# A change to a kernel

A Trainium2 kernel in raw Bass. Each change is traced through the code before it is run; then its result is given, and at the end why.

## The inputs

From the reference program:

~~~python
D_MODEL = 1024
BATCH = 1
SEQ = 512
DEPTH = 1
CHUNK = 64
N_MEM = 256
EPS = 1e-6
A_HEADS = 16
A_KV_HEADS = 2
A_HEAD_DIM = 64
A_GROUP = A_HEADS // A_KV_HEADS
WINDOW = 128
WIN_CHUNKS = WINDOW // CHUNK
KEY_SPAN = WIN_CHUNKS * CHUNK
REL_BUCKETS = 32
REL_MAX_DIST = WINDOW
X_HEADS = 4
X_HEAD_DIM = 128
POOL_WINDOWS = (2, 4, 8, 16)
POOL_GROUPS = len(POOL_WINDOWS)
POOL_GROUP_DIM = 128
POOL_WIDTH = POOL_GROUPS * POOL_GROUP_DIM
N_BRANCH = 3
D_FF = -(-8 * D_MODEL // 768) * 256
A_Q = A_HEADS * A_HEAD_DIM
A_KV = A_KV_HEADS * A_HEAD_DIM
X_Q = X_HEADS * X_HEAD_DIM
IN_COLS = A_Q + 2 * A_KV + X_Q + POOL_WIDTH + N_BRANCH * D_MODEL
kernel_name = "hybrid_swa_sink_pool_memxattn_block"
_drawn_inputs = setup_inputs
def setup_inputs(seed: int = 0) -> dict:
    key = jax.random.key(seed)
    ks = jax.random.split(key, 24)
    f32 = jnp.float32
    def nrm(k, shape, fan_in):
        return jax.random.normal(k, shape, f32) * (fan_in ** -0.5)
    def gain(k, shape):
        return jnp.ones(shape, f32) + 0.02 * jax.random.normal(k, shape, f32)
    L = DEPTH
    return {
        "x": jax.random.normal(ks[0], (BATCH, SEQ, D_MODEL), f32),
        "mem": jax.random.normal(ks[1], (BATCH, N_MEM, D_MODEL), f32),
        "norm_mix_pre": gain(ks[2], (L, D_MODEL)),
        "norm_mix_post": gain(ks[3], (L, D_MODEL)),
        "norm_mem": gain(ks[4], (L, D_MODEL)),
        "w_in": nrm(ks[5], (L, D_MODEL, IN_COLS), D_MODEL),
        "rel_bias": 0.1 * jax.random.normal(ks[6], (REL_BUCKETS, A_HEADS), f32),
        "attn_sinks": 0.5 * jax.random.normal(ks[7], (L, A_HEADS), f32),
        "w_mem_kv": nrm(ks[8], (L, D_MODEL, 2 * X_Q), D_MODEL),
        "w_pool_map": nrm(ks[9], (L, POOL_GROUPS, POOL_GROUP_DIM, POOL_GROUP_DIM), POOL_GROUP_DIM),
        "pool_scale": gain(ks[10], (L, POOL_WIDTH)),
        "w_branch_a": nrm(ks[11], (L, A_Q, D_MODEL), A_Q),
        "w_branch_x": nrm(ks[12], (L, X_Q, D_MODEL), X_Q),
        "w_branch_p": nrm(ks[13], (L, POOL_WIDTH, D_MODEL), POOL_WIDTH),
        "w_out": nrm(ks[14], (L, D_MODEL, D_MODEL), D_MODEL),
        "norm_ffn_pre": gain(ks[15], (L, D_MODEL)),
        "norm_ffn_post": gain(ks[16], (L, D_MODEL)),
        "w_ffn_gate": nrm(ks[17], (L, D_MODEL, D_FF), D_MODEL),
        "w_ffn_up": nrm(ks[18], (L, D_MODEL, D_FF), D_MODEL),
        "w_ffn_down": nrm(ks[19], (L, D_FF, D_MODEL), D_FF),
    }
def setup_inputs(seed=0):
    import zlib
    import numpy as np
    out = dict(_drawn_inputs(seed))
    spreads = {}
    factors = {'norm_mix_pre': 3.073,
     'norm_mix_post': 3.653,
     'norm_mem': 8.0,
     'rel_bias': 14.997,
     'attn_sinks': 64.0,
     'pool_scale': 9.841,
     'norm_ffn_pre': 3.447,
     'norm_ffn_post': 51.976}
    for name, (base, spread) in spreads.items():
        noise = np.random.default_rng([zlib.crc32(name.encode()), seed]).standard_normal(out[name].shape)
        drawn = base * np.exp(spread * noise) if base else spread * noise
        out[name] = __import__('jax').numpy.asarray(drawn.astype(out[name].dtype))
    for name, factor in factors.items():
        out[name] = (out[name] * factor).astype(out[name].dtype)
    return out
~~~

## The kernel

This version passes the check below. Parts that the changes do not touch are left out, as marked.

~~~python
import math
from contextlib import ExitStack
import numpy as np
import concourse.bass as bass
from concourse import mybir
F32 = mybir.dt.float32
F32R = mybir.dt.float32r
BF16 = mybir.dt.bfloat16
ALU = mybir.AluOpType
ACT = mybir.ActivationFunctionType
AX_X = mybir.AxisListType.X
P = 128
SEQ, D, N_MEM = 512, 1024, 256
TT, MT, KT = SEQ // P, N_MEM // P, D // P
# ... lines 15 to 18 left out
X_HEADS = 4
POOL_WINDOWS = (2, 4, 8, 16)
PAD = 16
D_FF = 2816
FT = D_FF // P
EPS = 1e-6
# ... lines 25 to 32 left out
A_UNITS = GROUPS * NC_
# ... lines 34 to 38 left out
TAIL = 8
# ... lines 40 to 65 left out
    for c, at in ((1, n - 2), (0, n - 6)):
# ... lines 67 to 71 left out
def encoder_block(nc, x, mem, g_mix_pre, g_mix_post, g_mem, w_in, rel_bias, sinks, w_mem_kv, w_pool_map,
# ... lines 73 to 79 left out
    at_stream = {g: n for n, g in enumerate(stream)}
# ... lines 81 to 86 left out
    def ap(t, offset, pattern):
        return bass.AP(t.tensor, t.offset + offset, pattern)
    def row_bcast(v, n=D):
        return ap(v, 0, [[0, P], [1, n]])
    BASE = 16512
    def sb(name, kb, shape, dt=F32):
        return nc.alloc_sbuf_tensor_at(name, shape, dt, offset=BASE + int(kb * KB))
    raw = [sb(f"raw{i}", 8 * i, [P, 2, 1024]) for i in range(2)]
    narrow_at = [16, 24, 32, 196]
    w_hi = [sb(f"w_hi{i}", a, [P, 8, P], F32R) for i, a in enumerate(narrow_at)]
# ... lines 97 to 102 stand in the diff
    bias = sb("bias", 104.5, [P, GROUPS, 4, KEYS])
    mv = sb("mv", 108.5, [P, MT, X_HEADS, P])
# ... lines 105 to 107 left out
    vT = sb("vT", 118.5, [P, CHUNK + SEQ])
    mrg_hi, mrg_lo = sb("mrg_hi", 96, [P, KT, SEQ], F32R), sb("mrg_lo", 112, [P, KT, SEQ], F32R)
    oa_hi, oa_lo = sb("oa_hi", 128, [P, 8, SEQ], F32R), sb("oa_lo", 144, [P, 8, SEQ], F32R)
# ... lines 111 to 119 stand in the diff
    rel_row = sb("rel_row", 180, [A_HEADS, 192])
    bias_back = sb("bias_back", 184, [P, GROUPS, 4, KEYS])
# ... lines 122 to 125 left out
    part = sb("part", 200, [P, SEQ])
    out_at = [40, 48, 56, 64, 72, 80, 88, 196]
    wo_hi = [sb(f"wo_hi{k}", a, [P, D], F32R) for k, a in enumerate(out_at)]
    wo_lo = [sb(f"wo_lo{k}", a + 4, [P, D], F32R) for k, a in enumerate(out_at)]
# ... lines 130 to 137 stand in the diff
    down_at = [188, 16, 24, 32, 196, 148, 156, 164, 172]
    ND = len(down_at)
    wd_hi = [sb(f"wd_hi{k}", a, [P, D], F32R) for k, a in enumerate(down_at)]
    wd_lo = [sb(f"wd_lo{k}", a + 4, [P, D], F32R) for k, a in enumerate(down_at)]
# ... lines 142 to 159 stand in the diff
    neg_max = [small(f"neg_max{i}", [P, 4]) for i in range(2)]
    sink_gap = [small(f"sink_gap{i}", [P, 4]) for i in range(2)]
    row_sum = [small(f"row_sum{i}", [P, 4]) for i in range(2)]
    denom = [small(f"denom{i}", [P, 4]) for i in range(2)]
    inv_denom = [small(f"inv_denom{i}", [P, 4]) for i in range(2)]
# ... lines 165 to 170 stand in the diff
            return pair[i // 2][:, i % 2, :]
        def row_banks(t):
            return pair[PAIR_OF[t]][:, :, :].rearrange("p a b -> p (a b)")
        def row_bank(t, h):
            return bk(2 * PAIR_OF[t] + h)
        scores = pair[2]
        def sem(name):
            return ctx.enter_context(nc.semaphore(name))
        raw_in = [sem(f"raw_in{i}") for i in range(2)]
        mem_loaded = [sem(f"mem_loaded{i}") for i in range(MT)]
        x_loaded = [sem(f"x_loaded{i}") for i in range(TT)]
        x_again = [sem(f"x_again{i}") for i in range(TT)]
# ... lines 183 to 201 stand in the diff
        w_mem_v = w_mem_kv.rearrange("(k p) n -> p k n", p=P)
        gate_v, up_v = (w.rearrange("(k p) n -> p k n", p=P) for w in (w_gate, w_up))
# ... lines 204 to 239 left out
        def wait_split_free(eng, s):
            kind, n = stream[s]
            if kind == "step" and n >= 3:
                eng.wait_ge(tile_full, step_end[n - 3])
            elif kind == "out" and n < 4:
                eng.wait_ge(tile_full, tile_no[("gate", 23)] + 1)
            elif kind == "out":
                eng.wait_ge(tile_full, len(tiles))
                eng.wait_ge(mrg_split, KT)
            elif kind == "ffn" and n < 3:
                eng.wait_ge(tile_full, len(tiles))
            elif kind == "ffn" and n == 3:
                eng.wait_ge(out_full, TT)
# ... lines 253 to 259 stand in the diff
                eng.wait_ge(ffn_full, 2 * FT)
            elif kind == "down":
                eng.wait_ge(down_used, n - ND + 1)
        def split_hi(eng, s):
            if s % 2 == 0:
                eng.wait_ge(raw_in[s // 2 % 2], 32 * (s // 4 + 1))
            wait_split_free(eng, s)
            eng.activation(split_at(s)[0], raw_view(s), ACT.Copy).then_inc(weights_hi, 1)
        def split_lo(eng, s):
            eng.wait_ge(weights_hi, s + 1)
            hi, lo = split_at(s)
            eng.tensor_tensor(lo, raw_view(s), hi.bitcast(F32), ALU.subtract).then_inc(weights_split, 1)
# ... lines 272 to 277 left out
        def o_at(u, hi):
            kind, a, b = unit_of(u)
            if kind == "a":
                return (oa_hi if hi else oa_lo)[:, 4 * a:4 * a + 4, CHUNK * b:CHUNK * b + CHUNK]
            return (ox_hi if hi else ox_lo)[:, a, 2 * P * b:2 * P * b + 2 * P]
# ... lines 283 to 291 stand in the diff
        E_MEM, E_X = 2 * MT, 2 * MT + 2 * TT
        E_MV, E_V = E_X + 2, E_X + 4
        block = ctx.enter_context(nc.Block())
        @block.sync
        def _(sp):
            chunks = len(stream) // 2
            def load_chunk(c):
                if c >= 2:
                    sp.wait_ge(weights_split, 2 * c - 2)
                for h, src in enumerate(chunk_halves(stream[2 * c])):
                    dst = raw[c % 2][:, h, :]
                    if len(src.shape) == 3:
                        dst = dst.rearrange("p (k n) -> p k n", k=4)
                    sp.dma_start(dst, src).then_inc(raw_in[c % 2], 16)
# ... lines 306 to 315 stand in the diff
            for half in range(2):
                for g in range(GROUPS):
                    for pr in range(4):
                        head = 8 * g + 4 * (pr % 2) + pr // 2 + 2 * half
                        sp.dma_start(bias_back[64 * half:64 * half + 64, g, pr, :],
# ... lines 321 to 345 stand in the diff
            pool.wait_ge(pool_chain, 1)
            pool.affine_select(out=ident[:, :], in_=ident[:, :], compare_op=ALU.not_equal, fill=1.0, base=0,
                               pattern=[[-1, P]], channel_multiplier=1).then_inc(consts_ready, 1)
            pool.memset(k_dup[:, :, 0:CHUNK], 0.0).then_inc(pads_ready, 1)
            pool.memset(vT[:, 0:CHUNK], 0.0).then_inc(pads_ready, 1)
            pool.wait_ge(consts_ready, PAD + 2)
            chain = [1]
            def link(ins):
                chain[0] += 1
# ... lines 355 to 362 stand in the diff
                inverse_rms(n)
            pool.wait_ge(rows_turned, E_V)
            for i in range(4):
                pool.memset(pooled[i][:, 0:PAD], 0.0).then_inc(pads_ready, 1)
            pool.wait_ge(pads_ready, 6)
            for g, w in enumerate(POOL_WINDOWS):
                src = pooled[g % 2]
# ... lines 370 to 380 left out
                pool.tensor_tensor(diff[:, PAD:], diff[:, PAD:], src[:, PAD:], ALU.subtract).then_inc(pool_diff_ready, 1)
            for n in range(NORM_MIX, NORM_MIX + 3 * TT):
                inverse_rms(n)
        def diff_at(g):
# ... lines 385 to 404 stand in the diff
                    act.wait_ge(o_full, u)
                act.activation(probsT[:, :, :], as4(bk(6)), ACT.Copy).then_inc(probsT_ready, 1)
            def exps(u):
# ... lines 408 to 410 left out
                if kind == "a":
                    for i in range(4):
                        act.activation(pr[:, i, :], pr[:, i, :], ACT.Exp, bias=neg_max[u % 2][:, i:i + 1],
                                       accum_out=row_sum[u % 2][:, i:i + 1])
                    act.activation(sink_gap[u % 2][:, :], sink_gap[u % 2][:, :], ACT.Exp).then_inc(exps_done, 1)
                else:
                    act.wait_ge(probs_turned, u - 1)
                    flat = pr[:, :, :].rearrange("p (t m) k -> p t (m k)", t=2)
                    for i in range(2):
                        ins = act.activation(flat[:, i, :], scores[:, i, 0:N_MEM], ACT.Exp,
                                             bias=neg_max[u % 2][:, i:i + 1], scale=X_SCALE,
                                             accum_out=row_sum[u % 2][:, i:i + 1])
# ... lines 423 to 426 left out
            def take(t):
                kind, i = t
                n = tile_no[t]
                src = bk(n % 4)
                act.wait_ge(tile_full, n + 1)
                if kind == "mem":
                    dst = mk[:, i, :] if i < X_HEADS else mvT[:, i - X_HEADS, :]
# ... lines 434 to 448 left out
                elif kind == "pin":
# ... lines 450 to 452 left out
                    act.activation(pooled[i % 2][:, PAD:], src, ACT.Copy).then_inc(tile_copied, 1)
                elif kind == "gate":
                    if i >= 12:
                        act.wait_ge(mrg_split, 2 * (i // 6) - 2)
                    act.activation(gates[:, i % 12, :], src, ACT.Copy).then_inc(tile_copied, 1)
                elif kind == "map":
                    act.activation(op_hi[:, i, :], src, ACT.Copy, scale=scale_p[:, i:i + 1]).then_inc(map_hi_done, 1)
# ... lines 460 to 465 left out
            def merged_hi(j):
                act.wait_ge(mixed_ready, j + 1)
# ... lines 468 to 484 stand in the diff
                    merged_hi(steps[s - 2][0][1])
                while done < stream_upto(s):
                    split_hi(act, done)
# ... lines 488 to 500 left out
                    sigmoids(steps[s][0][1])
            for j in (KT - 2, KT - 1):
# ... lines 503 to 511 stand in the diff
                done += 1
            for t in range(TT):
# ... lines 514 to 522 stand in the diff
            split_hi(act, done)
            done += 1
            h2_hi(TT - 1)
            for e in range(2 * FT):
# ... lines 527 to 530 left out
                if i < 2:
                    if f >= 1:
                        act.wait_ge(prod_ready, 2 * f - 1 + i)
                    act.activation(silu[i][:, :], bk(i), ACT.Silu).then_inc(silu_ready, 1)
                else:
                    n = 2 * f + i - 2
                    act.wait_ge(prod_ready, n + 1)
                    act.activation(f_hi[:, n, :], prod[i - 2][:, :], ACT.Copy).then_inc(f_hi_done, 1)
            while done < len(stream):
# ... lines 540 to 547 stand in the diff
            def link(ins):
# ... lines 549 to 559 stand in the diff
                ins = dve.tensor_copy(rel_row[:, a:b], relT[:, bucket:bucket + 1].to_broadcast([A_HEADS, b - a]))
# ... lines 561 to 574 stand in the diff
                dve.wait_ge(scores_full, u + 1)
                if kind == "a":
                    if u == 0:
# ... lines 578 to 581 left out
                        dve.wait_ge(smalls_loaded, 16 * 4)
                    if u >= 2:
                        dve.wait_ge(probs_turned, u - 1)
                    dve.scalar_tensor_tensor(out=pr[:, :, :].rearrange("p (a b) k -> p a b k", a=2),
# ... lines 586 to 588 left out
                                             op0=ALU.mult, op1=ALU.add).then_inc(scores_read, 1)
# ... lines 590 to 622 left out
            def merge(t):
# ... lines 624 to 631 left out
                dst = mixed[j % 2] if kind == "a" else part
                dve.tensor_tensor(dst[:, :], bk(n % 4), gate, ALU.mult).then_inc(tile_merged, 1)
                dve.wait_ge(tile_merged, merged_no[t])
                if kind != "a":
                    ins = dve.tensor_tensor(mixed[j % 2][:, :], mixed[j % 2][:, :], part[:, :], ALU.add)
# ... lines 637 to 640 left out
            def merged_lo(j):
                dve.wait_ge(mrg_hi_done, j + 1)
# ... lines 643 to 655 stand in the diff
                if 0 <= u - 2 < UNITS:
                    o_lo(u - 2)
# ... lines 658 to 660 left out
                    maxima(u)
                while done < stream_upto(s):
# ... lines 663 to 669 stand in the diff
                            map_lo(t[1])
# ... lines 671 to 676 stand in the diff
                    for e in range(E_X, E_V):
                        dve.wait_ge(rows_turned, e + 1)
                        if e < E_MV:
                            dst = mv[:, e - E_X, :, :]
                        else:
                            dst = v_c[:, 4 * (e - E_MV):4 * (e - E_MV) + 4, :]
                        dve.tensor_copy(dst, as4(bk(4 + e % 4))).then_inc(turned_split, 1)
                if 0 <= u < UNITS:
                    normalise(u)
            for t in steps[NS - 1]:
# ... lines 687 to 703 stand in the diff
                done += 1
# ... lines 705 to 725 stand in the diff
                dve.wait_ge(ffn_full, e + 1)
                if i >= 2:
                    n = 2 * f + i - 2
                    dve.wait_ge(silu_ready, n + 1)
                    dve.tensor_tensor(prod[i - 2][:, :], silu[i - 2][:, :], bk(i), ALU.mult).then_inc(prod_ready, 1)
                split_lo(dve, done)
                done += 1
                if i >= 2:
                    dve.wait_ge(f_hi_done, n + 1)
                    dve.tensor_tensor(f_lo[:, n, :], prod[i - 2][:, :], f_hi[:, n, :].bitcast(F32), ALU.subtract)\
                       .then_inc(f_split, 1)
                    dve.wait_ge(f_split, n + 1)
            while done < len(stream):
                split_lo(dve, done)
# ... lines 740 to 746 stand in the diff
                pairs = [(whi, xhi), (whi, xlo), (wlo, xhi)]
                if swap:
                    pairs = [(xhi, whi), (xhi, wlo), (xlo, whi)]
# ... lines 750 to 761 stand in the diff
                dst = bk(n % 4)
                if n >= 4:
# ... lines 764 to 768 left out
                if kind == "map":
                    pe.wait_ge(pool_diff_ready, i + 1)
                    pe.matmul(dst, w_map[:, i, :], diff_at(i)[:, PAD:], start=True, stop=True).then_inc(tile_full, 1)
                    return
                whi, wlo = w_hi[s % 3], w_lo[s % 3]
                pe.wait_ge(weights_split, at_stream[("step", s)] + 1)
                if kind == "mem":
                    xhi, xlo, dst = memT_hi, memT_lo, dst[:, 0:N_MEM]
# ... lines 777 to 798 left out
            def unit_scores(u):
# ... lines 800 to 804 left out
                if kind == "a":
                    pe.wait_ge(tile_copied, copied_no[("q", 4 * a + 3)])
                    for pr in range(4):
                        lo = 64 * (pr // 2)
# ... lines 809 to 811 left out
                else:
                    pe.wait_ge(tile_copied, copied_no[("qx", a)])
                    for i in range(2):
                        at = P * (2 * b + i)
                        ins = pe.matmul(scores[:, i, 0:N_MEM], qx[:, a, at:at + P], mk[:, a, :], start=True, stop=True)
                ins.then_inc(scores_full, 1)
            def unit_turn(u):
# ... lines 819 to 821 left out
                for i in range(4):
                    dst = i if u < A_UNITS else 2 * (i % 2) + i // 2
                    ins = pe.transpose(bk(6)[:, P * dst:P * dst + P], probs[u % 2][:, i, :], ident[:, :])
                ins.then_inc(probs_turned, 1)
            def unit_out(u):
# ... lines 827 to 830 left out
                if kind == "a":
                    for half in range(2):
                        ins = pe.matmul(bk(7)[64 * half:64 * half + 64, 0:2 * P], v_c[:, b, 64 * a:64 * a + 64],
                                        probsT[:, 2 * half:2 * half + 2, :], start=True, stop=True)
                else:
                    for m in range(MT):
# ... lines 837 to 852 stand in the diff
                u = s - UNIT0
# ... lines 854 to 858 left out
                    midway = None
# ... lines 860 to 869 stand in the diff
                        pe.wait_ge(turned_split, e - 3)
                        for h in range(X_HEADS):
                            ins = pe.transpose(bk(4 + e % 4)[:, P * h:P * h + P], mvT[:, h, P * m:P * m + P], ident[:, :])
                        ins.then_inc(rows_turned, 1)
                    for half in range(2):
                        e = E_MV + half
                        pe.wait_ge(turned_split, e - 3)
                        for i in range(4):
                            c = 4 * half + i
# ... lines 879 to 890 stand in the diff
                for k in range(KT):
                    if t == 0:
                        pe.wait_ge(weights_split, at_stream[("out", k)] + 1)
                        pe.wait_ge(mrg_split, k + 1)
                    for h in range(2):
                        ins = three(row_bank(t, h), wo_hi[k][:, 512 * h:512 * h + 512], wo_lo[k][:, 512 * h:512 * h + 512],
                                    mrg_hi[:, k, P * t:P * t + P], mrg_lo[:, k, P * t:P * t + P],
                                    k == 0, k == KT - 1, swap=True)
                    if t == TT - 1 and k == 5:
                        turn_h2(TT - 2)
                ins.then_inc(out_full, 1)
                if 1 <= t < TT - 1:
                    turn_h2(t - 1)
            def ffn_part(e, lo, hi):
                for k in range(KT):
                    ins = three(bk(e % 4)[:, lo:hi], w_hi[e % 4][:, k, :], w_lo[e % 4][:, k, :],
                                h2T_hi[:, k, lo:hi], h2T_lo[:, k, lo:hi], k == 0, k == KT - 1)
                return ins
            for e in range(EARLY):
                pe.wait_ge(weights_split, at_stream[("ffn", e)] + 1)
                pe.wait_ge(turned_split, E_V + 6)
                ffn_part(e, 0, 3 * P)
            turn_h2(TT - 1)
            pe.wait_ge(turned_split, E_V + 8)
            for e in range(EARLY):
                ffn_part(e, 3 * P, SEQ).then_inc(ffn_full, 1)
            for e in range(EARLY, 2 * FT):
                f, i = divmod(e, 4)
                pe.wait_ge(weights_split, at_stream[("ffn", e)] + 1)
# ... lines 920 to 928 stand in the diff
                return ins
            pe.wait_ge(turned_split, E_V + 8)
            for k in range(FT - TAIL):
                pe.wait_ge(weights_split, at_stream[("down", k)] + 1)
                pe.wait_ge(f_split, k + 1)
                for t in (0, 3, 1, 2):
                    if k == 0 and t == 1:
                        pe.wait_ge(silu_ready, FT)
                        pe.wait_ge(prod_ready, FT)
# ... lines 938 to 949 stand in the diff
def kernel(**inputs):
# ... lines 951 to 954 left out
    for name in _INS:
        a = np.ascontiguousarray(inputs[name])
        if name != "rel_bias":
# ... lines 958 to 965 stand in the diff
        arrays[f"in_{name}"] = a
# ... lines 967 to 971 left out
~~~

## The check

Each version is built for the chip and then run in the instruction-level simulator with its race detector on. The run must end, and the outputs must be finite and agree with the reference within bounds. A version can fail by a data race, a semaphore race, a deadlock, NaN or inf, wrong values, a read of memory that it has not written, or a refusal by the build. The simulator fills memory that was never written with NaN and refuses most reads of bytes that still belong to an earlier tile.

## Change 1, to the kernel above

~~~diff
--- before.py
+++ after.py
@@ -97,6 +97,7 @@
     w_lo = [sb(f"w_lo{i}", a + 4, [P, 8, P], F32R) for i, a in enumerate(narrow_at)]
     hT_hi, hT_lo = sb("hT_hi", 40, [P, KT, SEQ], F32R), sb("hT_lo", 56, [P, KT, SEQ], F32R)
     memT_hi, memT_lo = sb("memT_hi", 72, [P, KT, N_MEM], F32R), sb("memT_lo", 80, [P, KT, N_MEM], F32R)
+    hT, memT = sb("hT", 56, [P, KT, SEQ]), sb("memT", 80, [P, KT, N_MEM])
     gates = sb("gates", 72, [P, 12, SEQ])
     k_dup = sb("k_dup", 96, [P, GROUPS, CHUNK + SEQ])
     v_c = sb("v_c", 100.5, [P, NC_, P])
@@ -111,9 +112,8 @@
     x_in = sb("x_in", 128, [P, TT, D])
     mem_in = sb("mem_in", 144, [P, MT, D])
     square0 = sb("square0", 152, [P, D])
-    g_mem_b = sb("g_mem_b", 156, [P, D])
     q = sb("q", 160, [P, 4, NC_, 2, CHUNK])
-    g_mix_pre_b = sb("g_mix_pre_b", 172, [P, D])
+    diag_in = sb("diag_in", 173, [P, MT + TT, P])
     ox_hi, ox_lo = sb("ox_hi", 160, [P, 4, SEQ], F32R), sb("ox_lo", 168, [P, 4, SEQ], F32R)
     op_hi, op_lo = sb("op_hi", 176, [P, 4, SEQ], F32R), sb("op_lo", 184, [P, 4, SEQ], F32R)
     mvT = sb("mvT", 176, [P, X_HEADS, N_MEM])
@@ -130,8 +130,9 @@
     x1 = sb("x1", 128, [P, TT, D])
     g_post_b = sb("g_post_b", 144, [P, D])
     h2T_hi, h2T_lo = sb("h2T_hi", 148, [P, KT, SEQ], F32R), sb("h2T_lo", 164, [P, KT, SEQ], F32R)
+    h2T = sb("h2T", 164, [P, KT, SEQ])
     y = [sb(f"y{i}", 180 + 4 * i, [P, D]) for i in range(2)]
-    g_ffn_pre_b = sb("g_ffn_pre_b", 188, [P, D])
+    diag_h2 = sb("diag_h2", 188, [P, TT, P])
     f_hi, f_lo = sb("f_hi", 40, [P, FT, SEQ], F32R), sb("f_lo", 84, [P, FT, SEQ], F32R)
     silu = [sb(f"silu{i}", 180 + 2 * i, [P, SEQ]) for i in range(2)]
     prod = [sb(f"prod{i}", 184 + 2 * i, [P, SEQ]) for i in range(2)]
@@ -142,18 +143,17 @@
     w_map = sb("w_map", 204, [P, 4, P])
     square1 = sb("square1", 204, [P, D], BF16)
     ident = sb("ident", 206, [P, P])
-    gain_row = [sb(f"gain_row{i}", 188 + 4 * i, [1, D]) for i in range(2)]
-    ones_row = sb("ones_row", 196, [1, P])
     small_at = [206.5]
     def small(name, shape):
         t = sb(name, small_at[0], shape)
         small_at[0] += 32 * math.ceil(4 * int(np.prod(shape[1:])) / 32) / KB
         return t
+    gain_cols = {n: small(f"gain_{n}", [P, KT]) for n in ("mem", "pre", "ffn_pre")}
     sink = small("sink", [P, GROUPS, 4])
     scale_p = small("scale_p", [P, 4])
     inv_count = small("inv_count", [P, PAD])
-    minus_half = small("minus_half", [P, 1])
-    sumsq = small("sumsq", [P, 20])
+    minus_half, warm = small("minus_half", [P, 1]), small("warm", [P, 1])
+    part_meansq = small("part_meansq", [P, 26])
     meansq = small("meansq", [P, 20])
     rstd = small("rstd", [P, 20])
     row_max = [small(f"row_max{i}", [P, 4]) for i in range(2)]
@@ -165,6 +165,8 @@
     assert small_at[0] <= 207.8
     rel_dram = nc.dram_tensor("rel_scratch", [A_HEADS, 192], F32, kind="Internal").ap()
     NORM_MEM, NORM_X, NORM_MIX, NORM_POST = 0, MT, MT + TT, MT + 3 * TT
+    norm_parts = [1] * NORM_MIX + [2, 1] * TT + [2] * TT
+    norm_part = [sum(norm_parts[:n]) for n in range(len(norm_parts))]
     with ExitStack() as ctx:
         pair = [ctx.enter_context(nc.psum_tensor(f"pair{i}", [P, 2, SEQ], F32)) for i in range(4)]
         def bk(i):
@@ -183,19 +185,18 @@
         gain_loaded = {n: sem(f"gain_{n}") for n in ("mem", "pre", "post", "ffn_pre", "ffn_post")}
         rel_loaded, rel_built, rel_saved, bias_loaded = (sem(n) for n in ("rel_loaded", "rel_built", "rel_saved", "bias_loaded"))
         smalls_loaded = sem("smalls_loaded")
-        consts_ready, pads_ready = sem("consts_ready"), sem("pads_ready")
-        ones_ready, gain_spread, gain_copied = sem("ones_ready"), sem("gain_spread"), sem("gain_copied")
+        consts_ready, pads_ready, warmed = sem("consts_ready"), sem("pads_ready"), sem("warmed")
         pool_chain, vec_chain = sem("pool_chain"), sem("vec_chain")
         weights_hi, weights_split = sem("weights_hi"), sem("weights_split")
         squares_summed, rstd_ready = sem("squares_summed"), sem("rstd_ready")
-        rows_normed, rows_turned, turned_hi, turned_split = (sem(n) for n in ("rows_normed", "rows_turned", "turned_hi", "turned_split"))
+        diag_ready, rows_turned, turned_scaled, turned_hi, turned_split = (sem(n) for n in ("diag_ready", "rows_turned", "turned_scaled", "turned_hi", "turned_split"))
         tile_full, tile_copied, tile_merged = sem("tile_full"), sem("tile_copied"), sem("tile_merged")
         scores_full, scores_read, neg_max_ready, exps_done = (sem(n) for n in ("scores_full", "scores_read", "neg_max_ready", "exps_done"))
         probs_ready, probs_turned, probsT_ready = (sem(n) for n in ("probs_ready", "probs_turned", "probsT_ready"))
         o_full, o_hi_done, o_split = sem("o_full"), sem("o_hi_done"), sem("o_split")
         pool_diff_ready, map_hi_done = sem("pool_diff_ready"), sem("map_hi_done")
         sigmoid_ready, mixed_ready, mrg_hi_done, mrg_split = (sem(n) for n in ("sigmoid_ready", "mixed_ready", "mrg_hi_done", "mrg_split"))
-        out_full, x1_ready, h2_ready = sem("out_full"), sem("x1_ready"), sem("h2_ready")
+        out_full, rows_gained, x1_ready = sem("out_full"), sem("rows_gained"), sem("x1_ready")
         ffn_full, silu_ready, prod_ready, f_hi_done, f_split = (sem(n) for n in ("ffn_full", "silu_ready", "prod_ready", "f_hi_done", "f_split"))
         down_used, down_full, result_ready, stored = (sem(n) for n in ("down_used", "down_full", "result_ready", "stored"))
         w_in_v = w_in.rearrange("(k p) n -> p k n", p=P)
@@ -253,7 +254,7 @@
             elif kind == "ffn":
                 eng.wait_ge(ffn_full, n - 3)
             elif kind == "down" and n == 0:
-                eng.wait_ge(h2_ready, TT)
+                eng.wait_ge(rows_turned, E_V + 2 * TT)
             elif kind == "down" and n < 4:
                 eng.wait_ge(ffn_full, 2 * FT - 4 + n)
             elif kind == "down" and n < ND:
@@ -283,9 +284,9 @@
         def o_psum(u):
             v = bk(7)[:, 0:2 * P]
             return v.rearrange("p (j q) -> p j q", j=4) if u < A_UNITS else v
-        def turned_at(e, hi):
+        def turned_at(e, part):
             t, h = (e // 2, e % 2) if e < 2 * MT else (e // 2 - MT, e % 2)
-            dst = ((memT_hi, memT_lo) if e < 2 * MT else (hT_hi, hT_lo))[0 if hi else 1]
+            dst = ((memT_hi, memT_lo, memT) if e < 2 * MT else (hT_hi, hT_lo, hT))[("hi", "lo", "all").index(part)]
             return dst[:, 4 * h:4 * h + 4, P * t:P * t + P]
         def as4(v):
             return v.rearrange("p (j q) -> p j q", j=4)
@@ -306,10 +307,16 @@
             for m in range(MT):
                 sp.dma_start(mem_in[:, m, :], mem[P * m:P * m + P, :]).then_inc(mem_loaded[m], 16)
             load_chunk(0)
+            load_chunk(1)
             for t in range(TT):
                 sp.dma_start(x_in[:, t, :], x[P * t:P * t + P, :]).then_inc(x_loaded[t], 16)
-            load_chunk(1)
-            load_chunk(2)
+            for half in range(2):
+                sp.dma_start(sink[64 * half:64 * half + 64, :, :], ap(sinks, 8 * half, [[0, 64], [4, 2], [1, 4]]))\
+                  .then_inc(smalls_loaded, 16)
+            sp.dma_start(scale_p[:, :], pool_scale).then_inc(smalls_loaded, 16)
+            for c in range(2, 6):
+                load_chunk(c)
+            sp.dma_start(w_map[:, :, :], w_pool_map.rearrange("g c d -> c g d")).then_inc(smalls_loaded, 16)
             sp.wait_ge(rel_built, 1)
             sp.dma_start(rel_dram, rel_row[:, :]).then_inc(rel_saved, 16)
             sp.wait_ge(rel_saved, 16)
@@ -321,25 +328,25 @@
                                      ap(rel_dram, 192 * head, [[1, CHUNK], [1, KEYS]]))\
                           .then_inc(bias_loaded, 16)
             last_out = at_stream[("out", KT - 1)] // 2
-            for c in range(3, chunks):
+            for c in range(6, chunks):
                 load_chunk(c)
                 if c == last_out:
                     sp.wait_ge(tile_full, len(tiles))
                     for t in range(TT):
                         sp.dma_start(x1[:, t, :], x[P * t:P * t + P, :]).then_inc(x_again[t], 16)
                     sp.dma_start(g_post_b[:, :], row_bcast(g_mix_post)).then_inc(gain_loaded["post"], 16)
-                    sp.dma_start(g_ffn_pre_b[:, :], row_bcast(g_ffn_pre)).then_inc(gain_loaded["ffn_pre"], 16)
                 if c == at_stream[("ffn", 20)] // 2:
-                    sp.wait_ge(h2_ready, TT)
+                    sp.wait_ge(x1_ready, TT)
                     sp.dma_start(g_post_b[:, :], row_bcast(g_ffn_post)).then_inc(gain_loaded["ffn_post"], 16)
             for t in range(TT):
-                sp.wait_ge(result_ready, t + 1)
-                sp.dma_start(out[P * t:P * t + P, :], x1[:, t, :]).then_inc(stored, 16)
-            sp.wait_ge(stored, 16 * TT)
+                for h in range(2):
+                    sp.wait_ge(result_ready, 2 * t + h + 1)
+                    sp.dma_start(out[P * t:P * t + P, 512 * h:512 * h + 512], x1[:, t, 512 * h:512 * h + 512])\
+                      .then_inc(stored, 16)
+            sp.wait_ge(stored, 32 * TT)
         @block.gpsimd
         def _(pool):
             pool.memset(ident[:, :], 0.0).then_inc(pool_chain, 1)
-            pool.memset(ones_row[:, :], 1.0).then_inc(ones_ready, 1)
             pool.memset(minus_half[:, :], -0.5).then_inc(consts_ready, 1)
             for i in range(PAD):
                 pool.memset(inv_count[:, i:i + 1], 1.0 / (i + 1)).then_inc(consts_ready, 1)
@@ -355,8 +362,12 @@
                 ins.then_inc(pool_chain, 1)
                 pool.wait_ge(pool_chain, chain[0])
             def inverse_rms(n):
-                pool.wait_ge(squares_summed, n + 1)
-                link(pool.tensor_scalar(meansq[:, n:n + 1], sumsq[:, n:n + 1], 1.0 / D, EPS, ALU.mult, ALU.add))
+                c = norm_part[n]
+                pool.wait_ge(squares_summed, c + 1)
+                link(pool.tensor_scalar(meansq[:, n:n + 1], part_meansq[:, c:c + 1], 1.0, EPS, ALU.mult, ALU.add))
+                if norm_parts[n] == 2:
+                    pool.wait_ge(squares_summed, c + 2)
+                    link(pool.tensor_tensor(meansq[:, n:n + 1], meansq[:, n:n + 1], part_meansq[:, c + 1:c + 2], ALU.add))
                 pool.tensor_tensor(rstd[:, n:n + 1], meansq[:, n:n + 1], minus_half[:, :], ALU.pow)\
                     .then_inc(rstd_ready, 1)
             for n in range(MT + TT):
@@ -385,20 +396,19 @@
             return pooled[2 + (g + 1) % 2]
         @block.scalar
         def _(act):
-            for i, (name, g) in enumerate((("mem", g_mem), ("pre", g_mix_pre))):
-                act.dma_start(gain_row[i][:, :], ap(g, 0, [[D, 1], [1, D]])).then_inc(gain_loaded[name], 16)
+            for name, g in (("mem", g_mem), ("pre", g_mix_pre), ("ffn_pre", g_ffn_pre)):
+                act.dma_start(gain_cols[name][:, :], g).then_inc(gain_loaded[name], 16)
             act.dma_start(relT[:, :], rel_bias).then_inc(rel_loaded, 16)
-            for half in range(2):
-                act.dma_start(sink[64 * half:64 * half + 64, :, :], ap(sinks, 8 * half, [[0, 64], [4, 2], [1, 4]]))\
-                   .then_inc(smalls_loaded, 16)
-            act.dma_start(scale_p[:, :], pool_scale).then_inc(smalls_loaded, 16)
-            act.dma_start(w_map[:, :, :], w_pool_map.rearrange("g c d -> c g d")).then_inc(smalls_loaded, 16)
-            def sum_squares(src, n, scratch):
-                act.activation(scratch, src, ACT.Square, accum_out=sumsq[:, n:n + 1]).then_inc(squares_summed, 1)
-                act.wait_ge(squares_summed, n + 1)
+            act.wait_ge(consts_ready, 1)
+            act.activation(warm[:, :], minus_half[:, :], ACT.Square).then_inc(warmed, 1)
+            def mean_square(src, n, scratch, h=0):
+                c = norm_part[n] + h
+                act.activation(scratch, src, ACT.Square, scale=1.0 / math.sqrt(D),
+                               accum_out=part_meansq[:, c:c + 1]).then_inc(squares_summed, 1)
+                act.wait_ge(squares_summed, c + 1)
             def turn_hi(e):
-                act.wait_ge(rows_turned, e + 1)
-                act.activation(turned_at(e, True), as4(bk(4 + e % 4)), ACT.Copy).then_inc(turned_hi, 1)
+                act.wait_ge(turned_scaled, e + 1)
+                act.activation(turned_at(e, "hi"), turned_at(e, "all"), ACT.Copy).then_inc(turned_hi, 1)
             def probsT_copy(u):
                 act.wait_ge(probs_turned, u + 1)
                 if u >= 1:
@@ -468,17 +478,17 @@
                 act.activation(mrg_hi[:, j, :], mixed[j % 2][:, :], ACT.Copy).then_inc(mrg_hi_done, 1)
             for m in range(MT):
                 act.wait_ge(mem_loaded[m], 16)
-                sum_squares(mem_in[:, m, :], NORM_MEM + m, square0[:, :])
+                mean_square(mem_in[:, m, :], NORM_MEM + m, square0[:, :])
+            split_hi(act, 0)
             for e in range(E_MEM):
                 turn_hi(e)
-                if e % 2 == 1:
-                    split_hi(act, e // 2)
+            split_hi(act, 1)
             done = 2
             for s in range(NS):
                 u = s - UNIT0
                 if s < TT:
                     act.wait_ge(x_loaded[s], 16)
-                    sum_squares(x_in[:, s, :], NORM_X + s, square0[:, :])
+                    mean_square(x_in[:, s, :], NORM_X + s, square0[:, :])
                 if 0 <= u - 2 < UNITS:
                     o_hi(u - 2)
                 if s >= 2 and steps[s - 2][0][0] == "p":
@@ -503,9 +513,9 @@
                 merged_hi(j)
             def h2_hi(t):
                 for h in range(2):
-                    act.wait_ge(rows_turned, E_V + 2 * t + h + 1)
-                    act.activation(h2T_hi[:, 4 * h:4 * h + 4, P * t:P * t + P], as4(row_bank(t, h)), ACT.Copy)\
-                        .then_inc(turned_hi, 1)
+                    act.wait_ge(turned_scaled, E_X + 2 * t + h + 1)
+                    dst = (slice(None), slice(4 * h, 4 * h + 4), slice(P * t, P * t + P))
+                    act.activation(h2T_hi[dst], h2T[dst], ACT.Copy).then_inc(turned_hi, 1)
             n_out = at_stream[("ffn", 0)]
             while done < n_out:
                 split_hi(act, done)
@@ -514,9 +524,10 @@
                 if t >= 1:
                     h2_hi(t - 1)
                 act.wait_ge(out_full, t + 1)
-                sum_squares(row_banks(t), NORM_MIX + 2 * t, square1[:, :])
+                for h in range(2):
+                    mean_square(row_bank(t, h), NORM_MIX + 2 * t, square1[:, 0:512], h)
                 act.wait_ge(x1_ready, t + 1)
-                sum_squares(x1[:, t, :], NORM_MIX + 2 * t + 1, square1[:, :])
+                mean_square(x1[:, t, :], NORM_MIX + 2 * t + 1, square1[:, :])
                 if t < 3:
                     split_hi(act, done)
                     done += 1
@@ -540,8 +551,9 @@
                 split_hi(act, done)
                 done += 1
             for t in range(TT):
-                act.wait_ge(down_full, t + 1)
-                sum_squares(row_banks(t), NORM_POST + t, square1[:, :])
+                for h in range(2):
+                    act.wait_ge(down_full, 2 * t + h + 1)
+                    mean_square(row_bank(t, h), NORM_POST + t, square1[:, 0:512], h)
         @block.vector
         def _(dve):
             chain = [0]
@@ -549,11 +561,6 @@
                 chain[0] += 1
                 ins.then_inc(vec_chain, 1)
                 dve.wait_ge(vec_chain, chain[0])
-            def copy_gain(i, dst):
-                dve.wait_ge(gain_spread, i + 1)
-                dve.tensor_copy(dst, pair[i][:, :, :].rearrange("p a b -> p (a b)")).then_inc(gain_copied, 1)
-                dve.wait_ge(gain_copied, i + 1)
-            copy_gain(0, g_mem_b[:, :])
             dve.wait_ge(rel_loaded, 16)
             ranges = bucket_ranges()
             for n, (a, b, bucket) in enumerate(ranges):
@@ -561,14 +568,20 @@
                 if n == len(ranges) - 1:
                     ins = dve.memset(rel_row[:, b:192], 0.0)
             ins.then_inc(rel_built, 1)
-            def norm_rows(src, n, gain):
+            def make_diag(dst, n):
                 dve.wait_ge(rstd_ready, n + 1)
-                dve.scalar_tensor_tensor(out=src, in0=src, scalar=rstd[:, n:n + 1], in1=gain, op0=ALU.mult,
-                                         op1=ALU.mult).then_inc(rows_normed, 1)
+                dve.tensor_scalar(dst, ident[:, :], rstd[:, n:n + 1], None, ALU.mult).then_inc(diag_ready, 1)
+            def turned_gain(dst, src, h, name):
+                dve.tensor_tensor(dst, as4(src),
+                                  gain_cols[name][:, 4 * h:4 * h + 4].unsqueeze(2).to_broadcast([P, 4, P]),
+                                  ALU.mult).then_inc(turned_scaled, 1)
+            def turn_scale(e):
+                dve.wait_ge(rows_turned, e + 1)
+                turned_gain(turned_at(e, "all"), bk(4 + e % 4), e % 2, "mem" if e < E_MEM else "pre")
             def turn_lo(e):
                 dve.wait_ge(turned_hi, e + 1)
-                dve.tensor_tensor(turned_at(e, False), as4(bk(4 + e % 4)), turned_at(e, True).bitcast(F32),
-                                  ALU.subtract).then_inc(turned_split, 1)
+                dve.tensor_tensor(turned_at(e, "lo"), turned_at(e, "all"), turned_at(e, "hi").bitcast(F32), ALU.subtract)\
+                   .then_inc(turned_split, 1)
             def maxima(u):
                 kind, a, b = unit_of(u)
                 pr, mx = probs[u % 2], row_max[u % 2]
@@ -643,13 +656,17 @@
                 dve.tensor_tensor(mrg_lo[:, j, :], mixed[j % 2][:, :], mrg_hi[:, j, :].bitcast(F32), ALU.subtract)\
                    .then_inc(mrg_split, 1)
                 dve.wait_ge(mrg_split, j + 1)
+            dve.wait_ge(consts_ready, PAD + 2)
             for m in range(MT):
-                norm_rows(mem_in[:, m, :], NORM_MEM + m, g_mem_b[:, :])
-            copy_gain(1, g_mix_pre_b[:, :])
+                make_diag(diag_in[:, m, :], NORM_MEM + m)
+            dve.wait_ge(gain_loaded["mem"], 16)
+            for e in range(E_MEM):
+                turn_scale(e)
+            split_lo(dve, 0)
             for e in range(E_MEM):
                 turn_lo(e)
-                if e % 2 == 1:
-                    split_lo(dve, e // 2)
+            split_lo(dve, 1)
+            dve.wait_ge(gain_loaded["pre"], 16)
             done = 2
             for s in range(NS):
                 u = s - UNIT0
@@ -663,7 +680,7 @@
                     split_lo(dve, done)
                     done += 1
                 if s < TT:
-                    norm_rows(x_in[:, s, :], NORM_X + s, g_mix_pre_b[:, :])
+                    make_diag(diag_in[:, MT + s, :], NORM_X + s)
                 if s >= 1:
                     for t in steps[s - 1]:
                         if t[0] == "map":
@@ -671,6 +688,8 @@
                         elif t[0] in "axp":
                             merge(t)
                 if 1 <= s < 5:
+                    for e in range(E_MEM + 2 * (s - 1), E_MEM + 2 * s):
+                        turn_scale(e)
                     for e in range(E_MEM + 2 * (s - 1), E_MEM + 2 * s):
                         turn_lo(e)
                 if s == 11:
@@ -687,17 +706,23 @@
                 merge(t)
             for j in (KT - 2, KT - 1):
                 merged_lo(j)
-            def post_norm(t, n, ready, full):
-                dve.wait_ge(rstd_ready, n + 1)
-                link(dve.scalar_tensor_tensor(out=y[t % 2][:, :], in0=row_banks(t), scalar=rstd[:, n:n + 1],
-                                              in1=g_post_b[:, :], op0=ALU.mult, op1=ALU.mult))
-                dve.tensor_tensor(x1[:, t, :], x1[:, t, :], y[t % 2][:, :], ALU.add).then_inc(ready, 1)
+            def gained(t, h, n, number):
+                dve.wait_ge(squares_summed, norm_part[n] + h + 1)
+                dve.tensor_tensor(y[t % 2][:, 512 * h:512 * h + 512], row_bank(t, h),
+                                  g_post_b[:, 512 * h:512 * h + 512], ALU.mult).then_inc(rows_gained, 1)
+                dve.wait_ge(rows_gained, number)
+            def add_rows(t, n, lo, hi):
+                return dve.scalar_tensor_tensor(out=x1[:, t, lo:hi], in0=y[t % 2][:, lo:hi], scalar=rstd[:, n:n + 1],
+                                                in1=x1[:, t, lo:hi], op0=ALU.mult, op1=ALU.add)
+            def h2_scale(t):
+                for h in range(2):
+                    dve.wait_ge(rows_turned, E_V + 2 * t + h + 1)
+                    turned_gain(h2T[:, 4 * h:4 * h + 4, P * t:P * t + P], row_bank(t, h), h, "ffn_pre")
             def h2_lo(t):
                 for h in range(2):
-                    e = 2 * t + h
-                    dve.wait_ge(turned_hi, E_X + e + 1)
+                    dve.wait_ge(turned_hi, E_X + 2 * t + h + 1)
                     dst = (slice(None), slice(4 * h, 4 * h + 4), slice(P * t, P * t + P))
-                    dve.tensor_tensor(h2T_lo[dst], as4(row_bank(t, h)), h2T_hi[dst].bitcast(F32), ALU.subtract)\
+                    dve.tensor_tensor(h2T_lo[dst], h2T[dst], h2T_hi[dst].bitcast(F32), ALU.subtract)\
                        .then_inc(turned_split, 1)
             while done < at_stream[("ffn", 0)]:
                 split_lo(dve, done)
@@ -705,21 +730,25 @@
             dve.wait_ge(gain_loaded["post"], 16)
             dve.wait_ge(gain_loaded["ffn_pre"], 16)
             for t in range(TT):
+                dve.wait_ge(x_again[t], 16)
+                if t >= 2:
+                    dve.wait_ge(x1_ready, t - 1)
+                for h in range(2):
+                    gained(t, h, NORM_MIX + 2 * t, 2 * t + h + 1)
+                if t >= 1:
+                    h2_scale(t - 1)
+                dve.wait_ge(rstd_ready, NORM_MIX + 2 * t + 1)
+                add_rows(t, NORM_MIX + 2 * t, 0, D).then_inc(x1_ready, 1)
                 if t >= 1:
                     h2_lo(t - 1)
-                dve.wait_ge(x_again[t], 16)
-                if t >= 2:
-                    dve.wait_ge(rows_turned, E_V + 2 * t - 2)
-                post_norm(t, NORM_MIX + 2 * t, x1_ready, out_full)
                 n = NORM_MIX + 2 * t + 1
-                dve.wait_ge(rstd_ready, n + 1)
-                dve.scalar_tensor_tensor(out=y[t % 2][:, :], in0=x1[:, t, :], scalar=rstd[:, n:n + 1],
-                                         in1=g_ffn_pre_b[:, :], op0=ALU.mult, op1=ALU.mult).then_inc(h2_ready, 1)
                 if t < 3:
                     split_lo(dve, done)
                     done += 1
+                make_diag(diag_h2[:, t, :], n)
             split_lo(dve, done)
             done += 1
+            h2_scale(TT - 1)
             h2_lo(TT - 1)
             for e in range(2 * FT):
                 f, i = divmod(e, 4)
@@ -740,7 +769,13 @@
                 done += 1
             dve.wait_ge(gain_loaded["ffn_post"], 16)
             for t in range(TT):
-                post_norm(t, NORM_POST + t, result_ready, down_full)
+                if t >= 2:
+                    dve.wait_ge(result_ready, 2 * t - 2)
+                for h in range(2):
+                    gained(t, h, NORM_POST + t, 2 * TT + 2 * t + h + 1)
+                dve.wait_ge(rstd_ready, NORM_POST + t + 1)
+                for h in range(2):
+                    add_rows(t, NORM_POST + t, 512 * h, 512 * h + 512).then_inc(result_ready, 1)
         @block.tensor
         def _(pe):
             def three(dst, whi, wlo, xhi, xlo, first, last, swap=False):
@@ -750,12 +785,15 @@
                 for n, (a, b) in enumerate(pairs):
                     ins = pe.matmul(dst, a, b, start=first and n == 0, stop=last and n == 2)
                 return ins
+            def turn_by(dst, src, diag):
+                for i in range(4):
+                    ins = pe.matmul(dst[:, P * i:P * i + P], src[:, P * i:P * i + P], diag, start=True, stop=True)
+                ins.then_inc(rows_turned, 1)
             def turn_rows(src, e):
+                pe.wait_ge(diag_ready, e // 2 + 1)
                 if E_MEM <= e:
-                    pe.wait_ge(turned_split, e - 3)
-                for i in range(4):
-                    ins = pe.transpose(bk(4 + e % 4)[:, P * i:P * i + P], src[:, P * i:P * i + P], ident[:, :])
-                ins.then_inc(rows_turned, 1)
+                    pe.wait_ge(turned_scaled, e - 3)
+                turn_by(bk(4 + e % 4), src, diag_in[:, e // 2, :])
             def tile(t, s, midway=None):
                 kind, i = t
                 n = tile_no[t]
@@ -837,16 +875,7 @@
                         ins = pe.matmul(bk(7)[:, 0:2 * P], mv[:, m, a, :], probsT[:, 2 * m:2 * m + 2, :],
                                         start=(m == 0), stop=(m == MT - 1))
                 ins.then_inc(o_full, 1)
-            pe.wait_ge(ones_ready, 1)
-            for i, name in enumerate(("mem", "pre")):
-                pe.wait_ge(gain_loaded[name], 16)
-                for h in range(2):
-                    ins = pe.matmul(bk(2 * i + h), ones_row[:, :], gain_row[i][:, 512 * h:512 * h + 512],
-                                    start=True, stop=True)
-                ins.then_inc(gain_spread, 1)
-            pe.wait_ge(consts_ready, PAD + 2)
             for m in range(MT):
-                pe.wait_ge(rows_normed, m + 1)
                 for h in range(2):
                     turn_rows(mem_in[:, m, 512 * h:512 * h + 512], 2 * m + h)
             for s in range(NS):
@@ -860,10 +889,10 @@
                 if 0 <= u - 1 < UNITS:
                     unit_out(u - 1)
                 if s < TT:
-                    pe.wait_ge(rows_normed, MT + s + 1)
                     for h in range(2):
                         turn_rows(x_in[:, s, 512 * h:512 * h + 512], E_MEM + 2 * s + h)
                 if s == 10:
+                    pe.wait_ge(consts_ready, PAD + 2)
                     pe.wait_ge(tile_copied, copied_no[("v", 0)])
                     for m in range(MT):
                         e = E_X + m
@@ -879,12 +908,9 @@
                             ins = pe.transpose(bk(4 + e % 4)[:, P * i:P * i + P], vT[:, CHUNK * c:CHUNK * c + P], ident[:, :])
                         ins.then_inc(rows_turned, 1)
             def turn_h2(t):
-                pe.wait_ge(h2_ready, t + 1)
-                for h in range(2):
-                    for i in range(4):
-                        at = P * (4 * h + i)
-                        ins = pe.transpose(row_bank(t, h)[:, P * i:P * i + P], y[t % 2][:, at:at + P], ident[:, :])
-                    ins.then_inc(rows_turned, 1)
+                pe.wait_ge(diag_ready, MT + TT + t + 1)
+                for h in range(2):
+                    turn_by(row_bank(t, h), x1[:, t, 512 * h:512 * h + 512], diag_h2[:, t, :])
             for t in range(TT):
                 if t == 1:
                     pe.wait_ge(tile_merged, merged_no[tiles[-1]])
@@ -920,9 +946,9 @@
                 if f >= 1:
                     pe.wait_ge(silu_ready if i < 2 else prod_ready, 2 * f - 1 + i % 2)
                 ffn_part(e, 0, SEQ).then_inc(ffn_full, 1)
-            def down(t, k, inc=None):
+            def down(t, k, halves=(0, 1)):
                 s = k % ND
-                for h in range(2):
+                for h in halves:
                     ins = three(row_bank(t, h), wd_hi[s][:, 512 * h:512 * h + 512], wd_lo[s][:, 512 * h:512 * h + 512],
                                 f_hi[:, k, P * t:P * t + P], f_lo[:, k, P * t:P * t + P],
                                 k == 0, k == FT - 1, swap=True)
@@ -938,12 +964,13 @@
                     ins = down(t, k)
                 ins.then_inc(down_used, 1)
             for t in range(TT):
-                for k in range(FT - TAIL, FT):
-                    if t == 0:
-                        pe.wait_ge(weights_split, at_stream[("down", k)] + 1)
-                        pe.wait_ge(f_split, k + 1)
-                    ins = down(t, k)
-                ins.then_inc(down_full, 1)
+                for h in range(2):
+                    for k in range(FT - TAIL, FT):
+                        if t == 0 and h == 0:
+                            pe.wait_ge(weights_split, at_stream[("down", k)] + 1)
+                            pe.wait_ge(f_split, k + 1)
+                        ins = down(t, k, (h,))
+                    ins.then_inc(down_full, 1)
 _INS = ["x", "mem", "norm_mix_pre", "norm_mix_post", "norm_mem", "w_in", "rel_bias", "attn_sinks", "w_mem_kv",
         "w_pool_map", "pool_scale", "w_branch_a", "w_branch_x", "w_branch_p", "w_out", "norm_ffn_pre",
         "norm_ffn_post", "w_ffn_gate", "w_ffn_up", "w_ffn_down"]
@@ -958,8 +985,8 @@
             a = a[0]
         if name == "rel_bias":
             a = a.T
-        elif name == "pool_scale":
-            a = a.reshape(4, P).T
+        elif name in ("pool_scale", "norm_mem", "norm_mix_pre", "norm_ffn_pre"):
+            a = a.reshape(-1, P).T
         elif name == "attn_sinks":
             a = a.reshape(GROUPS, 2, 2, 2).transpose(2, 0, 3, 1)
         a = np.ascontiguousarray(a)
~~~

### Trace

1. The hunks in order.
 - `hT` at 56 and `memT` at 80 alias `hT_lo` and `memT_lo`. `g_mem_b` and `g_mix_pre_b` go, and `diag_in` takes 173 to 176 (6×512 B = 3 KB).
 - `h2T` at 164 aliases `h2T_lo`. `diag_h2` takes 188 to 190.
 - `gain_row` and `ones_row` go. The smalls gain three [P,8] tiles, `warm` and `part_meansq` [P,26].
 - `norm_parts` and `norm_part` are new. Semaphores `warmed`, `diag_ready`, `turned_scaled` and `rows_gained` come in.
 - The down n==0 gate becomes `rows_turned >= E_V + 2*TT`.
 - SP: load order, small loads, half-row stores.
 - Pool: means by part. ACT: gain columns, `mean_square`, and `turn_hi` from SBUF.
 - DVE: `make_diag`, `turn_scale`, `gained`, `add_rows`.
 - PE: a matmul by a diagonal replaces the transpose; `down` runs by halves.
 - Host: three gains reshaped to (-1,P).T.

2. Does `norm_part` match the wait counts? NORM_MIX = 6, so parts are six 1s, then [2,1]×4, then [2]×4: 6+12+8 = 26 columns. `norm_part[6]`=6, `[7]`=8, `[8]`=9, `[14]`=18, `[17]`=24. ACT issues mem 0,1, x 2..5, then per t two halves and one x1, then two halves per t, in that order. `wait_ge(squares_summed, c+1)` fits. The 20 `rstd` columns still cover n up to 17.

3. Pool adds `part*1.0+EPS`, then the second part; the Square scale 1/sqrt(D) makes each part a partial mean. `link` waits after each. The first `link` count is `chain=[1]`, and affine_select increments `consts_ready`, so the chain is 2 next. `pads_ready` and `consts_ready` still total PAD+2 = 18. ACT's `wait_ge(consts_ready, 1)` is met after memset(minus_half): all increments come from Pool, and the first is that memset. Could a later one meet it? Pool issue is FIFO, and the Trainium skill says GpSimd completion gates a waiter while its cores may run ahead; an instruction completes when all eight cores finish, and each core keeps order, so the first completes first.

4. Smalls in bytes: offset 206.5 KB. Three gains at 32 B = 96; sink [P,2,4] 32; scale_p 32; inv_count 64; minus_half 32; warm 32; part_meansq 104→128; meansq 80→96; rstd 96. That is 608 B. Then row_max, neg_max, sink_gap, row_sum, denom and inv_denom, each two of 32 B: 384 B. Total 992 B, or 0.97 KB, giving 207.47. The assert allows 207.8, or 1331 B. Lines 160 on may hold another small or so; about 339 B are spare.

5. `diag_in` at 173..176: `q` is [P,4,8,2,64] = 4096 floats = 16 KB at 160..176. Does q overlap diag_in? Yes: 173..176 is q[:,3,...] from byte 13 KB, with group index 3 at 172..176. When is q 3 copied? The old `g_mix_pre_b` at 172..176 had the same overlap and was read by DVE's `norm_rows` through s=3. The new last reader is PE's `turn_rows` at s=3. The q copy by ACT waits `tile_full` of its tile, and ACT q-3 follows PE. PE computes tiles in order; a tile issued after s=3's turn orders it, since matmuls complete in order. The steps list is left out, but mem steps (8 tiles, mk then mvT) come first and need no x; hT tiles need all of x's turns, since they stream SEQ columns, so every q tile comes after the `turned_split` of all x. That closes q. `mvT` at 176..180 lies past 176. `ox_hi`, `ox_lo` begin later.

6. `memT` aliases `memT_lo`: ACT rounds memT to hi, DVE subtracts in place at the same index. Elementwise, same 4-byte size, same access pattern, so it is safe. FP32R consumers get `_lo` written under the F32R tile. `hT` 56..72 matches `hT_lo`. Is `memT` at 80..88 free? `gates` at 72 is later, as before. `h2T` at 164..180 overlaps `ox_hi`, `ox_lo` and `op_hi`, whose last readers are tiles. `h2_scale(0)` writes after `rows_turned`, after out matmuls, after all tiles. It also replaces `h2T_lo`'s write timing harmlessly.

7. PE `turn_rows`: `diag_ready >= e//2+1`. DVE increments in order mem 0,1, x 0..3, h2 0..3; matches `MT+TT+t+1`. Does diag_ready imply mem_in landed? ACT waited `mem_loaded` and read, then Pool, then DVE; a transitive chain orders PE. For h2, `rstd_ready` of n = NORM_MIX+2t+1 follows ACT's read of x1 after `x1_ready`. Good. Is the orientation right? matmul(dst, src, diag) gives src.T @ diag: column j is scaled by rstd[j], where j is the row. Correct. Operands are FP32, as transpose's were; the output is [128,128] fp32 in a bank.

8. Four `start=True` matmuls per bank: each clears bits, not data, and none accumulates, so the skill's PSUM rule leaves the values intact. In a later matmul group k==0 starts anew.

9. Bank reuse: for e≥4, PE waits `turned_scaled >= e-3`. At e=4 it waits for 1, meaning scale of e=0, bank 4. Good. DVE at s does scale of x s-1, after make_diag for s. PE at s=2 waits `turned_scaled` for e=8: 5, produced at DVE s=1. DVE's s=2 is not needed. At s=10, mv turns wait `turned_split >= e-3` with e=12: 9, the split of 8; scale precedes split. The e values reach 15, waiting 12. Good. Scores are in pair 2 (banks 4, 5), unchanged timing.

10. DVE deadlock at the start: DVE make_diag mem, turn_scale e0..3, split_lo(0) needing ACT's split_hi(0), which sits after the mem squares. ACT then does turn_hi 0..3 needing turned_scaled; DVE gave them. split_hi(1) needs raw_in chunk 0 only. No cycle. Splits 0 and 1 are unchanged in count. `load_chunk(2)` waits `weights_split >= 2` and SP issues x loads first. Chunks 3..5 need splits 4, 6, 8 before `rel_built`'s save and the bias load. Does bias gate any such split? DVE waits for `bias_loaded` at u==0, s=UNIT0. chunk 5 needs `weights_split >= 8`; splits run by `stream_upto(s)`, prior to units needing them unless UNIT0 is small. Tile v copies and q need at least 8 mem tiles, so splits of steps past 8 precede unit 0: scores need q tiles over several steps. At s=10 `("v",0)` is turned, and `copied_no` waits for it. w_map is loaded behind chunk 5, before save. `smalls_loaded >= 64` (lines 578..) is a four-load sum: sink 2, scale 1, w_map 1 = 64. DVE's u==0 wait is 64. It is met after chunk 5.

11. Do PE steps with two tiles each consume splits? A step is one weight block `at_stream[("step", s)]`, and step s has list `steps[s]`. `wait_split_free` frees step n once tile `step_end[n-3]`. With one block per step, 8 splits need step 4 done, when s is about 4..7 by stream_upto. Unit scores need ("q",3), past 8 mem steps plus k steps, unless mem has been interleaved; UNIT0 is then around 10 or more given the s==10 v turn in idle banks 4..7. Closed.

12. `w_map` at 204..206 against `square1` at 204: ACT writes later, ordered by map tiles. `square1[:,0:512]` is rewritten by ACT alone with a wait each time.

13. Out phase: `gained(t,h)` waits `squares_summed >= norm_part+h+1`, so ACT's read of the bank is complete before DVE reads it: no ACT–DVE bank collision. y slot t%2: t≥2 waits `x1_ready >= t-1`, the add of t-2. `h2_scale(t-1)` needs `rows_turned` of t-1, by PE: turn_h2(t-1) is emitted after out matmuls of t (t=1: turn_h2(0) after row 1; t=2: turn_h2(1)); turn_h2(2) at t=3, k==5. PE's turn_h2(t) writes row_bank(t): DVE's `gained` read came before `diag_ready`. Good. Deadlock: DVE at t=1 needs squares of t=1, so PE out row 1, then turn_h2(0), whose diag came at DVE t=0. ACT t=1: h2_hi(0) first, needing `turned_scaled` E_X+1.., which DVE issues only after `gained(1,·)`, which needs `squares_summed` of t=1, which ACT issues only after h2_hi(0).

14. Follow that with numbers. ACT at t=1 executes `if t >= 1: h2_hi(t - 1)`, so `act.wait_ge(turned_scaled, 13)` with E_X = 12. DVE at t=1 executes `gained(1, 0, 8, 3)`, so `wait_ge(squares_summed, norm_part[8]+1 = 10)`. ACT has by then made 6+3 = 9. The tenth comes from mean_square(row_bank(1,0)), after `h2_hi(0)` in ACT's program. DVE's `h2_scale(0)`, which would raise `turned_scaled` from 12 to 13, follows `gained(1,0)` and `gained(1,1)`. Before t=1, DVE's t=0 has no h2_scale. No other statement increments `turned_scaled`: mem 4 and x 8 give 12 exactly. Is the ACT line really ahead of the squares? The hunk's context shows `if t >= 1: h2_hi(t - 1)` then `act.wait_ge(out_full, t + 1)`, then the new loop. Both queues are in program order for waits.

15. The before version had ACT's h2_hi(0) depend only on PE's `rows_turned`, so no such cycle existed there. The change placed DVE scaling between, and this order closes ACT → DVE → ACT.

16. Remaining: row stores wait `result_ready` 2t+h+1, final 32·4 = 128 matches eight stores. Tail y reuse waits `2t-2`, matching the adds of t-2. These hold.

17. Forecast: the earlier phases should run cleanly; at output row 1 ACT waits for 13 on `turned_scaled` and DVE for 10 on `squares_summed`, on every schedule. Everything after waits on them, so the run should stop without ending.

Verdict before the run: it deadlocks (chance of passing: 3 in 100).

### Result

The version deadlocked.

~~~text
DeadlockException: Deadlock detected!
simulate(): machine quiescent with 48 timeline(s) still parked — deadlock:
  core 0 I-1304: parked on SemWait { wait: SyncWait { sync_type: semaphore, id: 133, ant_name: Some("turned_scaled"), wait_mode: sem_ge_imm, wait_value: Some(13), wait_reg: None }, receive_overhead_ns: 8 }
  core 0 I-2461: parked on SemWait { wait: SyncWait { sync_type: semaphore, id: 129, ant_name: Some("squares_summed"), wait_mode: sem_ge_imm, wait_value: Some(10), wait_reg: None }, receive_overhead_ns: 7 }
  core 0 I-328: parked on SemWait { wait: SyncWait { sync_type: semaphore, id: 128, ant_name: Some("weights_split"), wait_mode: sem_ge_imm, wait_value: Some(76), wait_reg: None }, receive_overhead_ns: 0 }
  core 0 I-5244: parked on SemWait { wait: SyncWait { sync_type: semaphore, id: 131, ant_name: Some("diag_ready"), wait_mode: sem_ge_imm, wait_value: Some(8), wait_reg: None }, receive_overhead_ns: 29 }
[cut]
~~~

## Trying a fix

Step 14 found it: ACT's `h2_hi(0)` parks on `turned_scaled` 13, DVE's `gained(1, 0, …)` on `squares_summed` 10, and PE's `diag_ready` 8 follows. ACT must square row t before `h2_hi(t - 1)`, matching DVE's `gained` then `h2_scale` order.

~~~diff
--- before.py
+++ after.py
@@ -522,9 +522,9 @@
                 done += 1
             for t in range(TT):
+                act.wait_ge(out_full, t + 1)
+                for h in range(2):
+                    mean_square(row_bank(t, h), NORM_MIX + 2 * t, square1[:, 0:512], h)
                 if t >= 1:
                     h2_hi(t - 1)
-                act.wait_ge(out_full, t + 1)
-                for h in range(2):
-                    mean_square(row_bank(t, h), NORM_MIX + 2 * t, square1[:, 0:512], h)
                 act.wait_ge(x1_ready, t + 1)
                 mean_square(x1[:, t, :], NORM_MIX + 2 * t + 1, square1[:, :])
~~~

Row t's squares need only `out_full`, so `gained(t, …)` proceeds, then `h2_scale(t - 1)` feeds `h2_hi(t - 1)`. That still precedes ACT's wait on `x1_ready`, while DVE's `h2_lo` follows its own add, so no cycle remains there. PE's `turn_h2(2)` inside row 3 needs only row 2's diagonal. No count or space total moves. The remaining risk is a hidden race or a wrong value in the later phases, which the deadlock kept from running. Chance of passing: 88 in 100.

The patched version passed the check.

The run confirms that squaring row t before `h2_hi(t - 1)` removes the stall and that no later fault of this check was hidden behind it; the patched version was not run on a chip. The patch cures the fault and keeps the whole change. It gives up rounding row t-1 on ACT ahead of row t's squares. DVE's `h2_scale(t - 1)` could instead move before the `gained` calls (not run).

## Why change 1 failed

The deciding rule is in the code: each block issues its waits in program order, so an engine that is parked cannot reach an increment written further down its own stream. Before the change, the rounding in `h2_hi` took PE's turned row directly and needed nothing from DVE after the turn, so ACT's order was harmless. A chip running these waits would hang too (not run).

The trace in hindsight. The forecast was right: steps 13 and 14 decided it, and their numbers hold. One side remark is false: step 3 says that `pads_ready` and `consts_ready` total PAD+2 = 18, but only `consts_ready` does (1 + 16 + 1). `pads_ready` reaches 2 + 4 = 6, the value Pool waits for, and the forecast does not use the remark. In step 9, "DVE's s=2 is not needed" holds for the `turned_scaled` wait alone: PE's `turn_rows` at s=2 also waits for `diag_ready` 5, which DVE's `make_diag` raises at s=2. Steps 5, 6, 10, 11 and 12 rested on left-out lines, and "UNIT0 is then around 10" in step 11 was a guess. The failing run did not reach the tail in step 16; the patched version ran through it and passed. No second fault showed.

To carry over. When a change makes one engine wait on another inside a software-pipelined loop, write out the program order of every engine involved for the first trip that handles the previous row, and check that the waits close no cycle in which each engine waits ahead of the increment that the next one needs. One such wait alone is harmless; the cycle is what deadlocks.
